# A change to a kernel

A Trainium2 kernel in Tile. Each change is traced through the code before it is run; then its result is given, and at the end why.

## The inputs

From the reference program:

~~~python
D_MODEL = 1024
BATCH = 1
SEQ = 2048
DEPTH = 1
GRID_W = 64
CTX_LEN = 256
N_MIXERS = 4
N_MOD = 6
EPS = 1e-6
FFN_HIDDEN = -(-8 * D_MODEL // (3 * 256)) * 256
GLA_HEADS = 4
GLA_QK = D_MODEL // 2
GLA_VD = D_MODEL
GLA_DK = GLA_QK // GLA_HEADS
GLA_DV = GLA_VD // GLA_HEADS
GLA_RANK = 16
GLA_GATE_NORM = 16.0
GLA_CHUNK = 64
GLA_IN = 2 * GLA_QK + GLA_VD + D_MODEL + 2 * GLA_RANK
HY_SHORT = 3
HY_BANDS = 16
HY_EMB = 1 + 2 * HY_BANDS
HY_FILTER_DIM = 64
HY_DECAY_TARGET = 1e-2
HY_FAST_DECAY = 0.3
HY_SLOW_DECAY = 1.5
ML_HEADS = 4
ML_INNER = 2 * D_MODEL
ML_DH = ML_INNER // ML_HEADS
ML_BLOCK = 4
ML_NBLOCKS = ML_INNER // ML_BLOCK
ML_CONV = 3
ML_CHUNK = 64
S5_GROUP = 16
S5_GROUPS = D_MODEL // S5_GROUP
S5_STATE = 64
S5_DT_MIN = 1e-3
S5_DT_MAX = 1e-1
N_GLA = (DEPTH + 3) // N_MIXERS
N_HY = (DEPTH + 2) // N_MIXERS
N_ML = (DEPTH + 1) // N_MIXERS
N_S5 = DEPTH // N_MIXERS
kernel_name = 'hybrid_gla_hyena_mlstm_s5_trunk'
~~~

The reference program's inputs, by name, type and shape:

~~~text
x: float32 [1, 2048, 1024]
c: float32 [1, 1024]
ctx: float32 [1, 256, 1024]
c_ctx: float32 [1024]
mod_w: float32 [1, 1024, 6144]
mod_b: float32 [1, 6144]
norm_g: float32 [1, 4, 1024]
ffn_w_in: float32 [1, 1024, 5632]
ffn_w_out: float32 [1, 2816, 1024]
gla_w_in: float32 [1, 1024, 3104]
gla_w_gate: float32 [1, 2, 16, 512]
gla_b_gate: float32 [1, 2, 512]
gla_norm_g: float32 [1, 256]
gla_w_out: float32 [1, 1024, 1024]
hy_w_in: float32 [0, 1024, 3072]
hy_conv_w: float32 [0, 3, 3072]
hy_conv_b: float32 [0, 3072]
hy_f_w1: float32 [0, 33, 64]
hy_f_b1: float32 [0, 64]
hy_f_w2: float32 [0, 64, 64]
hy_f_b2: float32 [0, 64]
hy_f_w3: float32 [0, 64, 2048]
hy_f_freq: float32 [0, 64]
hy_f_bias: float32 [0, 1024]
hy_w_out: float32 [0, 1024, 1024]
ml_w_in: float32 [0, 1024, 4096]
ml_conv_w: float32 [0, 3, 2048]
ml_conv_b: float32 [0, 2048]
ml_w_q: float32 [0, 512, 4, 4]
ml_w_k: float32 [0, 512, 4, 4]
ml_w_v: float32 [0, 512, 4, 4]
ml_w_gates: float32 [0, 2, 6144, 8]
ml_b_gates: float32 [0, 2, 8]
ml_norm_g: float32 [0, 2048]
ml_skip: float32 [0, 2048]
ml_w_out: float32 [0, 2048, 1024]
s5_lam_re: float32 [0, 2, 64, 64]
s5_lam_im: float32 [0, 2, 64, 64]
s5_log_dt: float32 [0, 2, 64]
s5_b_re: float32 [0, 64, 64, 16]
s5_b_im: float32 [0, 64, 64, 16]
s5_c_re: float32 [0, 64, 16, 64]
s5_c_im: float32 [0, 64, 16, 64]
s5_d: float32 [0, 1024]
s5_w_glu: float32 [0, 1024, 2048]
~~~

## The kernel

This version passes the check below. Parts that the changes do not touch are left out, as marked.

~~~python
from contextlib import ExitStack
import concourse.bass as bass
from concourse import mybir
from concourse.masks import make_identity
from concourse._compat import with_exitstack
F32 = mybir.dt.float32
F32R = mybir.dt.float32r
I32 = mybir.dt.int32
AF = mybir.ActivationFunctionType
ALU = mybir.AluOpType
PSUM = bass.MemoryType.PSUM
DRAM = bass.MemoryType.DRAM
D = 1024
S = 2048
SC = 256
F = 2816
H = 4
DK = 128
DV = 256
EPS = 1e-6
KT = D // 128
GT = 512
NG = S // GT
NC_ = S // 128
FT = F // 128
NFP = FT // 2
# ... lines 27 to 33 stand in the diff
    cst = ctx.enter_context(tc.tile_pool(name="cst", bufs=1))
    dram = ctx.enter_context(tc.tile_pool(name="dram", bufs=1, space=DRAM))
# ... lines 36 to 42 stand in the diff
    l1_d = [dram.tile([128, D], F32, name=f"l1_d{c}") for c in range(NC_)]
    op_d = [dram.tile([128, D], F32, name=f"op_d{c}") for c in range(NC_)]
    ub_d = [dram.tile([128, D], F32, name=f"ub_d{c}") for c in range(NC_)]
    qb_d = [dram.tile([128, H, 128], F32, name=f"qb_d{c}") for c in range(NC_)]
    ident = cst.tile([128, 128], F32, name="ident")
    make_identity(nc, ident)
    col = cst.tile([128, 100], F32, name="col")
    sync.dma_start(out=col, in_=cols)
    ones = cst.tile([128, 128], F32, name="ones")
    nc.gpsimd.memset(ones, 1.0)
    nhalf = cst.tile([128, 4], F32, name="nhalf")
    nc.gpsimd.memset(nhalf, -0.5)
    mcol = cst.tile([128, 3, 3, KT], F32, name="mcol")
    A_d = [dram.tile([1, D], F32, name=f"A_d{j}") for j in range(2)]
    lnDb = cst.tile([128, NC_ + 2, H, 2], F32, name="lnDb")
    fb = cst.tile([128, NC_, H], F32, name="fb")
    pT = ExitStack()
    tbp = pT.enter_context(tc.tile_pool(name="tbp", bufs=1))
    Tb = tbp.tile([128, H, DV], F32, name="Tb")
    def split(src, hi, lo, e_hi="act"):
        if e_hi == "act":
            nc.scalar.copy(out=hi, in_=src)
        else:
            nc.vector.tensor_copy(out=hi, in_=src)
        nc.vector.tensor_sub(out=lo, in0=src, in1=hi.bitcast(F32))
    def rstd_of(pool, ss, n, width, tag):
        m = pool.tile([128, n], F32, name="m" + tag, tag="m" + tag, bufs=3)
        nc.gpsimd.tensor_scalar(out=m, in0=ss, scalar1=1.0 / width, scalar2=EPS, op0=ALU.mult, op1=ALU.add)
        rs = pool.tile([128, n], F32, name="r" + tag, tag="r" + tag, bufs=3)
        nc.gpsimd.tensor_tensor(out=rs, in0=m, in1=nhalf[:, 0:n], op=ALU.pow)
        return rs
    def mm3(ps, ahi, alo, bhi, blo, start, stop):
        nc.tensor.matmul(out=ps, lhsT=ahi, rhs=bhi, start=start, stop=False)
        nc.tensor.matmul(out=ps, lhsT=ahi, rhs=blo, start=False, stop=False)
        nc.tensor.matmul(out=ps, lhsT=alo, rhs=bhi, start=False, stop=stop)
    def norm_tile(pool, src, rtag):
# ... lines 79 to 81 left out
        rs = rstd_of(pool, ss, 1, float(D), rtag)
        nc.vector.tensor_scalar_mul(out=junk, in0=src, scalar1=rs[:, 0:1])
        return junk
    def transp_mod(psp, ptag, nb, xhs, k, dst, sc, sh):
        n = len(xhs)
        tp = psp.tile([128, 512], F32, name="tp", tag=ptag, bufs=nb)
        for t in range(n):
            nc.tensor.transpose(out=tp[:, 128 * t:128 * t + 128], in_=xhs[t][:, 128 * k:128 * k + 128], identity=ident)
        nc.scalar.activation(out=dst, in_=tp[:, 0:128 * n], func=AF.Identity, scale=sc, bias=sh)
    p1 = ExitStack()
    p1t = ExitStack()
    hk = p1t.enter_context(tc.tile_pool(name="hk", bufs=2, side="right"))
    wp = p1t.enter_context(tc.tile_pool(name="wp", bufs=2, side="right"))
    c1 = p1.enter_context(tc.tile_pool(name="c1", bufs=1))
    hp = p1.enter_context(tc.tile_pool(name="hp", bufs=2))
    def norm_rows(src, nt):
        xhs = []
        for t in range(nt):
            xt = hp.tile([128, D], F32, name="xt", tag="xt", bufs=2)
            sync.dma_start(out=xt, in_=src[128 * t:128 * t + 128, :])
            xhs.append(norm_tile(hp, xt, "a"))
        return xhs
# ... lines 104 to 111 left out
    with tc.tile_pool(name="pro", bufs=1) as pro, tc.tile_pool(name="prop", bufs=1, space=PSUM) as prop:
        pm = [prop.tile([128, 512], F32, name=f"pm{n}") for n in range(3)]
        macc = [pro.tile([128, 512], F32, name=f"macc{a}") for a in range(2)]
        for k in range(KT):
# ... lines 116 to 118 left out
            for n in range(3):
                nc.tensor.matmul(out=pm[n][0:2, :], lhsT=siluT[:, k, :], rhs=mw[:, 512 * n:512 * n + 512],
                                 start=(k == 0), stop=(k == KT - 1))
            for a in range(2):
                if k == 0:
                    nc.vector.tensor_scalar_mul(out=macc[a], in0=mw[:, 1536:2048], scalar1=silu[:, a, 0:1])
                else:
                    nc.vector.scalar_tensor_tensor(out=macc[a], in0=mw[:, 1536:2048], scalar=silu[:, a, k:k + 1], in1=macc[a],
                                                   op0=ALU.mult, op1=ALU.add)
            if k == 4:
                xh_ctx = norm_rows(cx, SC // 128)
        mrow = pro.tile([2, 1536], F32, name="mrow")
        for n in range(3):
            nc.scalar.copy(out=mrow[:, 512 * n:512 * n + 512], in_=pm[n][0:2, :])
        pmc = prop.tile([128, 16, 2], F32, name="pmc")
        pmd = prop.tile([128, 2, 4, 2], F32, name="pmd")
        for n in range(12):
            nc.tensor.transpose(out=pmc[:, n, :], in_=mrow[:, 128 * n:128 * n + 128], identity=ident[0:2, 0:2])
        for a in range(2):
            for n in range(4):
                nc.tensor.matmul(out=pmd[:, a, n, :], lhsT=macc[a][:, 128 * n:128 * n + 128], rhs=ones[:, 0:2], start=True, stop=True)
        for a in range(2):
            nc.vector.tensor_add(out=mcol[:, a, 0, :], in0=pmc[:, 0:8, a], in1=col[:, 16:24])
            nc.vector.tensor_add(out=mcol[:, a, 1, 0:4], in0=pmc[:, 8:12, a], in1=col[:, 24:28])
            nc.vector.tensor_add(out=mcol[:, a, 1, 4:8], in0=pmd[:, a, :, 0], in1=col[:, 28:32])
            nc.vector.scalar_tensor_tensor(out=mcol[:, a, 1, :], in0=mcol[:, a, 1, :], scalar=1.0, in1=col[:, 64:72],
                                           op0=ALU.add, op1=ALU.mult)
    gp = p1.enter_context(tc.tile_pool(name="gp", bufs=1, reuse_waits="tile"))
    ps1 = p1t.enter_context(tc.tile_pool(name="ps1", bufs=1, space=PSUM, reuse_waits="tile"))
    psg = p1.enter_context(tc.tile_pool(name="psg", bufs=1, space=PSUM, reuse_waits="tile", side="right"))
    mask = [c1.tile([128, 128], I32, name=f"mask{z}") for z in range(2)]
    rst = c1.tile([128, 4, 129], F32, name="rst")
    gcs = c1.tile([128, 4, 129], F32, name="gcs")
    nc.gpsimd.memset(rst, 1.0)
# ... lines 153 to 163 stand in the diff
        for z in range(2):
            nc.vector.tensor_copy(out=mask[z], in_=ctf[:, 128 * z:128 * z + 128])
        for z in range(2):
            t1 = hp.tile([128, D], F32, name="t1", tag="xt", bufs=2)
            sync.dma_start(out=t1[:, 0:512], in_=wgate[z])
            nc.vector.tensor_copy(out=wg[z], in_=t1[:, 0:512])
            nc.vector.tensor_sub(out=t1[:, 0:512], in0=t1[:, 0:512], in1=wg[z].bitcast(F32))
            nc.vector.tensor_scalar_mul(out=t1[:, 0:512], in0=t1[:, 0:512], scalar1=col[:, 99:100])
            nc.vector.scalar_tensor_tensor(out=wg[z], in0=wg[z].bitcast(F32), scalar=col[:, 98:99], in1=t1[:, 0:512],
                                           op0=ALU.mult, op1=ALU.add)
    def make_h(xhs, nt, a):
        hi = [hk.tile([128, GT], F32R, name="hhi", tag="hhi", bufs=10) for k in range(KT)]
        lo = [hk.tile([128, GT], F32R, name="hlo", tag="hlo", bufs=10) for k in range(KT)]
# ... lines 177 to 205 stand in the diff
    def evac(dst, src):
        ev[0] += 1
        if ev[0] % 2:
            nc.scalar.copy(out=dst, in_=src)
# ... lines 210 to 276 stand in the diff
        return psg.tile(shape, F32, name=name, tag="ga", bufs=4)
    def gates(g, cp, z):
        d = pairs.setdefault((g, cp), {})
        if z in d:
            return
        i = 1 if g == NG else g % 2
        gc = NC_ if g == NG else 4 * g + 2 * cp
# ... lines 284 to 287 left out
        for hh in range(2):
            pre = gtile([128, 2, 256], "pre")
            for h2 in range(2):
                h = 2 * hh + h2
                nc.tensor.matmul(out=pre[:, h2, :], lhsT=wg[z][:, 128 * h:128 * h + 128],
                                 rhs=glrS[i][:, 256 * cp:256 * cp + 256], start=True, stop=True)
# ... lines 294 to 296 left out
            nc.scalar.activation(out=ab, in_=ab, func=AF.Exp, scale=-1.0)
            nc.scalar.activation(out=ab, in_=ab, func=AF.Ln, bias=1.0)
            nc.vector.scalar_tensor_tensor(out=gcs[:, :, 1:129], in0=pre, scalar=0.0, in1=ab,
                                           op0=ALU.min, op1=ALU.subtract)
            nc.vector.tensor_tensor_scan(out=flat(cs[:, 4 * hh:4 * hh + 4, :]), data0=flat(rst), data1=flat(gcs),
                                         initial=0.0, op0=ALU.mult, op1=ALU.add)
        mid = gp.tile([128, 2 * H, 1], F32, name="mid", tag="mid", bufs=2)
        nc.vector.tensor_scalar_mul(out=mid, in0=cs[:, :, 64:65], scalar1=1.0 / 16)
        nc.vector.scalar_tensor_tensor(out=cs, in0=cs, scalar=1.0 / 16, in1=mid.to_broadcast([128, 2 * H, 129]),
                                       op0=ALU.mult, op1=ALU.subtract)
        lnD = (d["lnDf"] if z == 0 else lnDb[:, gc:gc + 2]).rearrange("p c h j -> p h c j")
# ... lines 308 to 315 left out
    def gla_stages(g, i, c, first):
        is_ctx = g == NG
        gc = (NC_ + c) if is_ctx else 4 * g + c
# ... lines 319 to 340 left out
        def s1():
            e["ks"], e["qs"] = [], []
            for z in range(2):
# ... lines 344 to 346 left out
                B, sg = e["cs"][z][:, :, 1 - z:129 - z], (1.0, -1.0)[z]
# ... lines 348 to 371 left out
        def s2():
# ... lines 373 to 377 left out
                        nc.tensor.matmul(out=sc[:, h, :], lhsT=e["ks"][z][:, h, :], rhs=e["qs"][z][:, h, :], start=True, stop=True)
# ... lines 379 to 386 left out
                    nc.tensor.transpose(out=kt[:, h, :], in_=e["ks"][z][:, h, :], identity=ident)
# ... lines 388 to 391 left out
            if not is_ctx:
# ... lines 393 to 396 left out
                e["ts"] = gp.tile([128, H, DV], F32, name="ts", tag="ts", bufs=1)
                for h in range(H):
                    nc.scalar.activation(out=e["ts"][:, h, :], in_=Tf[:, h, :], func=AF.Copy, scale=e["fz"][:, h:h + 1])
        def s3():
            vhi, vlo = e["vhi"], e["vlo"]
            for z in range(2):
# ... lines 403 to 407 left out
                for hh in range(2):
# ... lines 409 to 414 left out
                    if z == 0:
# ... lines 416 to 418 left out
                            nc.vector.tensor_add(out=Tf[:, hs, :], in0=e["ts"][:, hs, :], in1=U)
                        else:
                            for h2 in range(2):
                                h = 2 * hh + h2
                                nc.vector.scalar_tensor_tensor(out=Tf[:, h, :], in0=Tf[:, h, :], scalar=e["fz"][:, h:h + 1],
                                                               in1=U[:, h2, :], op0=ALU.mult, op1=ALU.add)
                    elif is_ctx and c == 0:
                        nc.scalar.copy(out=Tb[:, hs, :], in_=U)
                    elif is_ctx:
                        nc.scalar.copy(out=ub[:, hs, :], in_=U)
                    else:
                        for h2 in range(2):
                            h = 2 * hh + h2
                            nc.scalar.activation(out=ub[:, h, :], in_=U[:, h2, :], func=AF.Copy, scale=fb[:, gc - 1, h:h + 1])
                if z == 1:
                    if is_ctx and c == 1:
                        fx = gp.tile([128, H], F32, name="fx", tag="fx", bufs=1)
                        nc.vector.tensor_add(out=fx, in0=lnDb[:, NC_ + 1, :, 1], in1=lnDb[:, NC_, :, 0])
                        nc.scalar.activation(out=fx, in_=fx, func=AF.Exp)
                        for h in range(H):
                            nc.vector.scalar_tensor_tensor(out=Tb[:, h, :], in0=ub[:, h, :], scalar=fx[:, h:h + 1],
                                                           in1=Tb[:, h, :], op0=ALU.mult, op1=ALU.add)
                    elif not is_ctx:
                        st.dma_start(out=ub_d[gc], in_=ub.rearrange("p h v -> p (h v)"))
            if is_ctx:
                return
            osb = gp.tile([128, H, DV], F32, name="osb", tag="osb", bufs=1)
            for hh in range(2):
                o = gtile([128, 2, DV], "o")
                for h2 in range(2):
                    h = 2 * hh + h2
                    vs = slice(DV * h, DV * h + DV)
                    mm3(o[:, h2, :], e["phi"][:, h, :], e["plo"][:, h, :], vhi[:, vs], vlo[:, vs], True, False)
                    nc.tensor.matmul(out=o[:, h2, :], lhsT=e["qs"][0][:, h, :], rhs=e["ts"][:, h, :], start=False, stop=True)
                nc.scalar.copy(out=osb[:, 2 * hh:2 * hh + 2, :], in_=o)
# ... lines 454 to 479 stand in the diff
        st8 = {}
        def accum(sg, k0):
            if k0 == 0:
                st8[sg] = mp.tile([128, D], F32, name="acc", tag="acc", bufs=1)
            acc = st8[sg]
            for k in range(k0, k0 + 1):
                mw = mp.tile([128, D], F32, name="xt", tag="xt", bufs=2)
                sync.dma_start(out=mw, in_=modw[128 * k:128 * k + 128, D * sg:D * sg + D])
                if k == 0:
                    nc.vector.tensor_scalar_mul(out=acc, in0=mw, scalar1=silu[:, 0, 0:1])
                else:
                    nc.vector.scalar_tensor_tensor(out=acc, in0=mw, scalar=silu[:, 0, k:k + 1], in1=acc,
                                                   op0=ALU.mult, op1=ALU.add)
        def finish(sg):
            acc = st8[sg]
            if sg in (2, 5):
                j = 0 if sg == 2 else 1
# ... lines 497 to 503 stand in the diff
                sync.dma_start(out=b2, in_=rows[2 * j + 1:2 * j + 2, :].to_broadcast([128, D]))
# ... lines 505 to 511 stand in the diff
                if sg == 4:
                    nc.vector.scalar_tensor_tensor(out=mcol[:, 2, 1, :], in0=mcol[:, 2, 1, :], scalar=1.0,
# ... lines 514 to 527 stand in the diff
    stages = []
    for c in range(2):
        stages += gla_stages(NG, 1, c, c == 0)
    gaps = (2, 2, 1, 1)
    LAST_AT = 12
    mu = []
    for g in range(NG):
        h = hn[0]
        pu = proj_units(g, h, GT)
# ... lines 537 to 539 left out
        if g + 1 < NG:
            for t in range(4):
                extra[17 + t] = lambda t=t: xh_n.extend(norm_rows(x[GT * (g + 1) + 128 * t:GT * (g + 1) + 128 * t + 128, :], 1))
        if g == 1:
            mu = mod_units()
        wait = 0
        is_last = g == NG - 1
        if is_last:
            tail = pu[-3:]
            pu = pu[:-3]
        for i, u in enumerate(pu):
            u()
            if not is_last and i + 1 == nq:
                for c in range(4):
# ... lines 554 to 561 stand in the diff
                        stages.pop(0)()
                    for f in slots.get(i + 1 - LAST_AT, ()):
                        f()
                elif stages:
                    stages.pop(0)()
            else:
                wait -= 1
                if stages and wait <= 0:
                    ph = (len(stages) - 1) % 4
                    stages.pop(0)()
                    wait = gaps[3 - ph]
            if g == NG - 2 and i + 1 == len(pu):
                slots = {}
                for c in range(4):
                    for z, f in enumerate(gla_stages(g + 1, (g + 1) % 2, c, False)):
                        slots.setdefault(2 * c + z, []).append(f)
        if g + 1 < NG:
            hn[0] = make_h(xh_n, 4, 0)
    p1.close()
    last_exp = last["exp"]
    p2 = ExitStack()
    p2t = ExitStack()
    sp = p2.enter_context(tc.tile_pool(name="sp", bufs=2, reuse_waits="tile"))
    c2 = p2.enter_context(tc.tile_pool(name="c2", bufs=1, reuse_waits="tile"))
    ps2 = p2t.enter_context(tc.tile_pool(name="ps2", bufs=1, space=PSUM, reuse_waits="tile", side="right"))
    wo = {}
    def load_wo(ks, pool, spool):
        for k in ks:
            wo[k] = [pool.tile([128, D], F32R, name=f"wo_{n}{k}") for n in ("hi", "lo")]
# ... lines 591 to 610 stand in the diff
                sync.dma_start(out=ub.rearrange("p h v -> p (h v)"), in_=ub_d[gc])
            qb = sp.tile([128, H, 128], F32, name="qb2", tag="qb2", bufs=3)
            sync.dma_start(out=qb, in_=qb_d[gc])
# ... lines 614 to 621 stand in the diff
                    nc.scalar.activation(out=E[0][:, h, :], in_=Tb[:, h, :], func=AF.Copy, scale=fb[:, gc, h:h + 1])
            e["q"], e["s"] = qb, E[0]
            if gc:
                nxt = sp.tile([128, H, DV], F32, name="E", tag="E", bufs=3)
                for h in range(H):
                    nc.vector.scalar_tensor_tensor(out=nxt[:, h, :], in0=E[0][:, h, :], scalar=fb[:, gc - 1, h:h + 1],
                                                   in1=ub[:, h, :], op0=ALU.mult, op1=ALU.add)
                E[0] = nxt
        def b1():
            op = e["op"]
            ss = sp.tile([128, H], F32, name="ssh", tag="ssh", bufs=3)
            on = sp.tile([128, H, DV], F32, name="on", tag="on", bufs=2)
            for hh in range(2):
                o = ps2.tile([128, 2, DV], F32, name="o2", tag="pa", bufs=4)
                for h2 in range(2):
                    h = 2 * hh + h2
                    nc.tensor.matmul(out=o[:, h2, :], lhsT=e["q"][:, h, :], rhs=e["s"][:, h, :], start=True, stop=True)
                hs = slice(2 * hh, 2 * hh + 2)
                nc.vector.tensor_add(out=op[:, hs, :], in0=o, in1=op[:, hs, :])
                for h2 in range(2):
                    h = 2 * hh + h2
# ... lines 643 to 671 stand in the diff
                e["y"] = sq.tile([128, D], F32, name="y2", tag="y2", bufs=2)
                e["ss2"] = sq.tile([128, 2], F32, name="ss2", tag="ss2", bufs=2)
                e["py"] = []
            ns = slice(512 * n, 512 * n + 512)
            py = ps2y.tile([128, 512], F32, name="py", tag="py", bufs=4)
            for k in range(KT):
                mm3(py, ohi[:, k, :], olo[:, k, :], wo[k][0][:, ns], wo[k][1][:, ns], k == 0, k == KT - 1)
            nc.scalar.activation(out=e["y"][:, ns], in_=py, func=AF.Square, accum_out=e["ss2"][:, n:n + 1])
            e["py"].append(py)
        def b4(xhs):
            y, ss2, pys = e["y"], e["ss2"], e["py"]
            xt = sq.tile([128, D], F32, name="xt2", tag="xt2", bufs=2)
            sync.dma_start(out=xt, in_=x[128 * gc:128 * gc + 128, :])
            sst = sq.tile([128, 1], F32, name="sst", tag="sst", bufs=2)
            nc.gpsimd.tensor_tensor(out=sst, in0=ss2[:, 0:1], in1=ss2[:, 1:2], op=ALU.add)
            rs = rstd_of(sq, sst, 1, float(D), "y")
            for n in range(2):
                ns = slice(512 * n, 512 * n + 512)
                nc.vector.scalar_tensor_tensor(out=y[:, ns], in0=pys[n], scalar=rs[:, 0:1], in1=A2[:, ns],
                                               op0=ALU.mult, op1=ALU.mult)
# ... lines 692 to 698 stand in the diff
        def hmod(k):
            hf = sq.tile([128, GT], F32, name="hf2", tag="hf2", bufs=4)
            transp_mod(ps2, "pa", 4, xhs, k, hf, mcol[:, 2, 1, k:k + 1], mcol[:, 2, 0, k:k + 1])
            return hf
        def first(k):
            st.dma_start(out=Td[P1 if k < 4 else P2][k % 4], in_=hmod(k))
        def second(k):
            eng = nc.gpsimd if g else nc.vector
            bl = sq.tile([128, D], F32, name="bl", tag="xt2", bufs=2)
            b11, b21 = bl[:, 0:GT], bl[:, GT:D]
# ... lines 709 to 711 left out
            st.dma_start(out=Td[P3][k], in_=b22)
            def comb(i, out, x, y):
                eng.tensor_tensor(out=out, in0=x, in1=y, op=ALU.subtract)
                st.dma_start(out=Td[i][k], in_=out)
            comb(P5, b11, b12, b11)
            comb(P7, b12, b22, b12)
            t2 = sq.tile([128, GT], F32, name="t2", tag="hf2", bufs=4)
            comb(P6, t2, b22, b11)
            comb(P4, b21, b21, t2)
        if n1:
            return [lambda k=k: first(k) for k in range(KT)]
        return [lambda k=k: second(k) for k in range(4)]
    order = list(range(NC_ - 1, -1, -1))
    bk = [back(gc) for gc in order]
    with tc.issue_after(last_exp):
# ... lines 727 to 744 stand in the diff
    c2b = p2.enter_context(tc.tile_pool(name="c2b", bufs=1, reuse_waits="tile", side="right"))
    ps2y = p2.enter_context(tc.tile_pool(name="ps2y", bufs=1, space=PSUM, reuse_waits="tile"))
# ... lines 747 to 753 stand in the diff
        bk[i][3](0)
        if i + 1 < NC_:
            bk[i + 1][2]()
        if i + 2 < NC_:
            bk[i + 2][1]()
        bk[i][3](1)
        if i + 3 < NC_:
            bk[i + 3][0]()
        for _ in range(3 if gc // 4 % 2 == 0 else 2):
            if pend:
                pend.pop(0)()
        bk[i][4](xhs[gc // 4])
        if gc % 4 == 0:
            pend += h2_units(gc // 4, xhs[gc // 4][::-1])
# ... lines 768 to 780 left out
    def load_T(p, i):
        pool = hL if i in (P1, P2, P6) else hR
        t = pool.tile([128, 4, 2, GT], F32R, name=f"T{i}", tag=f"T{i}", bufs=1)
        for k in range(4):
            raw = t[:, k, 1, :].bitcast(F32)
# ... lines 786 to 807 left out
    class Feat:
# ... lines 809 to 836 left out
        def product(self, i):
            src = self.block(i)
# ... lines 839 to 854 left out
            for k in range(4):
                ks = slice(128 * k, 128 * k + 128)
# ... lines 857 to 916 left out
    rA = p4.enter_context(tc.tile_pool(name="rA", bufs=1, reuse_waits="tile"))
    y4 = p4.enter_context(tc.tile_pool(name="y4", bufs=1, reuse_waits="tile"))
    rC = p4.enter_context(tc.tile_pool(name="rC", bufs=1, reuse_waits="tile"))
    ps4 = {"W": p4.enter_context(tc.tile_pool(name="ps4", bufs=1, space=PSUM, reuse_waits="tile")),
           "X": p4.enter_context(tc.tile_pool(name="ps4x", bufs=1, space=PSUM, reuse_waits="tile", side="right"))}
    count = {"ar": 0, "wr": 0}
    def slot(tag):
        i = count[tag] % 14
        count[tag] += 1
        pool, sfx, nb = (rA, "", 5) if i < 5 else (rC, "2", 9)
# ... lines 927 to 929 left out
    def ring(tag, src):
        t = slot(tag)
        raw = t[:, 1, :].bitcast(F32)
        sync.dma_start(out=raw, in_=src)
        nc.scalar.copy(out=t[:, 0, :], in_=raw)
        nc.vector.tensor_sub(out=t[:, 1, :], in0=raw, in1=t[:, 0, :].bitcast(F32))
        return t
    def w2_block(i, fp):
        if i not in (P1, P2, P3):
            return ring("wr", W_d[i][fp])
        half, nn = {P1: (0, 0), P2: (1, 0), P3: (1, 1)}[i]
        raw = rA.tile([128, 512], F32, name="wraw", tag="wraw", bufs=4)
        sync.dma_start(out=raw, in_=w2[fp + NFP * half, :, 512 * nn:512 * nn + 512])
        t = slot("wr")
        nc.scalar.copy(out=t[:, 0, :], in_=raw)
# ... lines 945 to 952 left out
    def finish(y, ss, gc):
        l1 = y4.tile([128, D], F32, name="l14", tag="l14", bufs=2)
        sync.dma_start(out=l1, in_=l1_d[gc])
        nc.gpsimd.tensor_tensor(out=ss[:, 2:3], in0=ss[:, 0:1], in1=ss[:, 1:2], op=ALU.add)
        rs = rstd_of(y4, ss[:, 2:3], 1, float(D), "z")
        nc.vector.scalar_tensor_tensor(out=y, in0=y, scalar=rs[:, 0:1], in1=l1, op0=ALU.mult, op1=ALU.add)
        st.dma_start(out=out[128 * gc:128 * gc + 128, :], in_=y)
    def out_group(p, tx, tw, last):
        lo, hi = slice(0, 512), slice(512, 1024)
# ... lines 962 to 967 left out
        for i in CHAIN:
# ... lines 969 to 976 left out
            def post(j):
# ... lines 978 to 980 left out
                elif i == P2:
                    nc.vector.tensor_add(out=y0[j][:, lo], in0=y0[j][:, lo], in1=ps)
                    square(y0[j], 0, s0[j], y0[j][:, lo])
                    scale5(y0[j], 0, y0[j][:, lo])
                elif i == P6:
                    nc.scalar.copy(out=y1[j][:, lo], in_=ps)
                elif i == P7:
                    nc.scalar.copy(out=y1[j][:, hi], in_=ps)
                elif i == P5:
                    nc.vector.tensor_add(out=y1[j][:, hi], in0=y1[j][:, hi], in1=ps)
                    square(y1[j], 1, s1[j], y1[j][:, hi])
                    scale5(y1[j], 1, y1[j][:, hi])
                elif i == P4:
                    nc.vector.tensor_add(out=y1[j][:, lo], in0=y1[j][:, lo], in1=ps)
                    square(y1[j], 0, s1[j], y1[j][:, lo])
                    scale5(y1[j], 0, y1[j][:, lo])
                    finish(y1[j], s1[j], 4 * (2 * p) + j)
                else:
                    square(y0[j], 1, s0[j], ps)
                    scale5(y0[j], 1, ps)
                    finish(y0[j], s0[j], 4 * (2 * p + 1) + j)
# ... lines 1002 to 1008 left out
                for fp in range(NFP):
                    a, w = ring("ar", S_d[p][i][fp]), w2_block(i, fp)
                    for j in range(4):
                        mm(j, fp, a, w)
                        if fp == NFP - 1:
                            post(j)
# ... lines 1015 to 1021 stand in the diff
    a = {}
    a["x"] = np.ascontiguousarray(i["x"][0])
    a["cx"] = np.ascontiguousarray(i["ctx"][0])
    a["modw"] = np.ascontiguousarray(i["mod_w"][0])
    mb = i["mod_b"][0]
    ng = i["norm_g"][0]
    sel = np.zeros((2, 128), f)
# ... lines 1029 to 1031 left out
    a["cols"] = np.ascontiguousarray(np.concatenate(
        [i["c"][0].reshape(8, 128), i["c_ctx"].reshape(8, 128), mb.reshape(48, 128), ng.reshape(32, 128),
         i["gla_norm_g"][0].reshape(2, 128), sel], axis=0).T)
    a["rows"] = np.ascontiguousarray(np.stack([mb[2 * D:3 * D], ng[1], mb[5 * D:6 * D], ng[3]]))
    t = np.arange(128)
    tp = t[:, None]
    cs = np.zeros((128, 256), f)
    cs[:, 0:128] = -(tp <= t[None]).astype(f)
    cs[:, 128:256] = -(tp >= t[None]).astype(f)
    a["consts"] = cs
    w = i["gla_w_in"][0]
# ... lines 1043 to 1053 stand in the diff
            wg[z, 32 * r + 16 * z:32 * r + 16 * z + 16] = i["gla_w_gate"][0, z]
        wg[z, 96] = i["gla_b_gate"][0, z]
        wg[z, 97] = i["gla_b_gate"][0, z]
    a["wgate"] = wg
    a["wout"] = np.ascontiguousarray(i["gla_w_out"][0])
    w1 = i["ffn_w_in"][0]
    a["w1"] = np.ascontiguousarray(np.stack([colp(w1[:, 0:F]), colp(w1[:, F:])], axis=1).reshape(2 * FT, 128, 1024))
    a["w2"] = np.ascontiguousarray(i["ffn_w_out"][0].reshape(FT, 128, D))
    return a
def kernel(**inputs):
    import numpy as np
# ... lines 1065 to 1067 left out
    inputs = {n: np.asarray(v) for n, v in inputs.items()}
    arrays = _layout(inputs)
    nc = bacc.Bacc("TRN2", target_bir_lowering=False, num_devices=1)
    args = [nc.dram_tensor(n, arrays[n].shape, mybir.dt.from_np(arrays[n].dtype), kind="ExternalInput").ap()
            for n in _ORDER]
    args.append(nc.dram_tensor("out_0_dram", (S, D), F32, kind="ExternalOutput").ap())
    with tile.TileContext(nc) as tc:
        trunk(tc, *args)
    r = run_bass_kernel_spmd(nc, [arrays], core_ids=[0])
    return r.results[0]["out_0_dram"].reshape(1, S, D)
~~~

## The check

Each version is built for the chip and then run in the instruction-level simulator with its race detector on. The run must end, and the outputs must be finite and agree with the reference within bounds. A version can fail by a data race, a semaphore race, a deadlock, NaN or inf, wrong values, a read of memory that it has not written, or a refusal by the build. The simulator fills memory that was never written with NaN and refuses most reads of bytes that still belong to an earlier tile. Tile gives a tile its slot at its first write; tiles of one tag take their slots in the order in which the code first writes them, while other ready work may be reordered; a deadlock over slots is found when the kernel is built. The race detector takes semaphore waits and drains, with what follows from them, as order. Queue order serves between TensorE's matmuls and transposes, except in the row-tile case below; on another engine it does not order a compute instruction's write after an earlier compute instruction's read, whatever the distance. It also counts as data races, when nothing orders them, two engines on one PSUM bank and 32-partition quadrant, reads included; two matmuls from different row tiles of one tiling mode into one bank and quadrant; and two Pool instructions in which different Q7 cores both read or both write the same 16 partitions, the cores being counted from each operand's start partition. A wait on an engine's compute instruction covers its earlier compute instructions. Most reads of SBUF or PSUM bytes last written under another tensor's name are refused, padding included.

## Change 1, to the kernel above

~~~diff
--- before.py
+++ after.py
@@ -27,7 +27,7 @@
 P1, P2, P3, P4, P5, P6, P7 = range(7)
 CHAIN = (P1, P2, P6, P7, P5, P4, P3)
 @with_exitstack
-def trunk(ctx, tc, x, cx, modw, cols, rows, consts, wqkr, wv, wvg, wgate, wout, w1, w2, out):
+def trunk(ctx, tc, x, cx, modw, cols, rows, consts, wqk, wvr, wgl, wgate, wout, w1, w2, out):
     nc = tc.nc
     sync = nc.sync
     st = nc.sync
@@ -36,7 +36,7 @@
     q_d = [dram.tile([H, 128, GT], F32, name=f"q_d{g}") for g in range(NG)]
     k_d = [dram.tile([H, 128, GT], F32, name=f"k_d{g}") for g in range(NG + 1)]
     v_d = [dram.tile([4, 128, D], F32, name=f"v_d{g}") for g in range(NG + 1)]
-    r_d = [dram.tile([KT, 128, GT], F32, name=f"r_d{g}") for g in range(NG)]
+    r_d = [dram.tile([128, D], F32, name=f"r_d{c}") for c in range(NC_)]
     T_d = [[dram.tile([4, 128, GT], F32, name=f"T_d{p}{i}") for i in range(7)] for p in range(2)]
     S_d = [[dram.tile([NFP, 128, GT], F32, name=f"S_d{p}{i}") for i in range(7)] for p in range(2)]
     W_d = [dram.tile([NFP, 128, 512], F32, name=f"W_d{i}") for i in range(7)]
@@ -153,11 +153,18 @@
     nc.gpsimd.memset(rst[:, :, 0:1], 0.0)
     nc.gpsimd.memset(gcs[:, :, 0:1], 0.0)
     Tf = gp.tile([128, H, DV], F32, name="Tf")
-    glt = [c1.tile([128, 128], F32R, name=f"glt{i}") for i in range(4)]
-    for i in range(4):
-        nc.vector.tensor_copy(out=glt[i][:, 96:128], in_=ones[:, 0:32])
+    wgs = c1.tile([128, KT, 64], F32R, name="wgs")
     glrS = [c1.tile([128, GT], F32R, name=f"glrS{i}") for i in range(2)]
+    for i in range(2):
+        nc.vector.tensor_copy(out=glrS[i][96:128, :].rearrange("p (a t) -> p a t", a=4),
+                              in_=ones[96:128, :].unsqueeze(1).to_broadcast([32, 4, 128]))
     wg = [c1.tile([128, 512], F32R, name=f"wg{z}") for z in range(2)]
+    def load_wgl():
+        t1 = hp.tile([128, D], F32, name="t1", tag="xt", bufs=2)
+        sync.dma_start(out=t1[:, 0:256], in_=wgl)
+        raw = t1[:, 0:256].rearrange("p (k c) -> p k c", k=KT)
+        nc.vector.tensor_copy(out=wgs[:, :, 0:32], in_=raw)
+        nc.vector.tensor_sub(out=wgs[:, :, 32:64], in0=raw, in1=wgs[:, :, 0:32].bitcast(F32))
     def load_consts():
         ctf = hp.tile([128, D], F32, name="ctf", tag="xt", bufs=2)
         sync.dma_start(out=ctf[:, 0:256], in_=consts)
@@ -177,29 +184,14 @@
         n = 128 * nt
         for k in range(KT):
             hf = hp.tile([128, GT], F32, name="hf", tag="hf", bufs=2)
-            transp_mod(ps1, "tp", 2, xhs, k, hf[:, 0:n], mcol[:, a, 1, k:k + 1], mcol[:, a, 0, k:k + 1])
+            transp_mod(ps1, "pj", 4, xhs, k, hf[:, 0:n], mcol[:, a, 1, k:k + 1], mcol[:, a, 0, k:k + 1])
             split(hf[:, 0:n], hi[k][:, 0:n], lo[k][:, 0:n], "dve")
         return hi, lo
-    def load_vg(src):
-        w = wp.tile([128, 4, 288], F32, name="wfg", tag="wf", bufs=2)
+    def load_w(src):
+        w = wp.tile([128, D], F32, name="wf", tag="wf", bufs=2)
         sync.dma_start(out=w, in_=src)
-        hi = wp.tile([128, 4, 320], F32R, name="whig", tag="whi", bufs=3)
-        lo = wp.tile([128, 4, 256], F32R, name="wlog", tag="wlo", bufs=3)
-        nc.scalar.copy(out=hi[:, :, 0:288], in_=w)
-        nc.vector.tensor_sub(out=lo, in0=w[:, :, 0:256], in1=hi[:, :, 0:256].bitcast(F32))
-        nc.vector.tensor_sub(out=hi[:, :, 288:320], in0=w[:, :, 256:288], in1=hi[:, :, 256:288].bitcast(F32))
-        return hi, lo
-    def load_w(src, tag, wpool, width=1024):
-        nb = 5 if tag else 3
-        if wpool is wp:
-            w = wpool.tile([128, 1152], F32, name="wf", tag="wf", bufs=2)[:, 0:width]
-            sync.dma_start(out=w, in_=src)
-            hi = wpool.tile([128, 1280], F32R, name="whi", tag="whi", bufs=3)[:, 0:width]
-        else:
-            w = wpool.tile([128, width], F32, name="wf" + tag, tag="wf" + tag, bufs=2)
-            sync.dma_start(out=w, in_=src)
-            hi = wpool.tile([128, width], F32R, name="whi" + tag, tag="whi" + tag, bufs=nb)
-        lo = wpool.tile([128, width], F32R, name="wlo" + tag, tag="wlo" + tag, bufs=nb)
+        hi = wp.tile([128, D], F32R, name="whi", tag="whi", bufs=3)
+        lo = wp.tile([128, D], F32R, name="wlo", tag="wlo", bufs=3)
         split(w, hi, lo)
         return hi, lo
     ev = [0]
@@ -210,67 +202,49 @@
         else:
             nc.vector.tensor_copy(out=dst, in_=src)
     def col_proj(src, h, n, dst):
-        whi, wlo = load_w(src, "", wp)
-        ps = ps1.tile([128, 512], F32, name="pj", tag="pj", bufs=2)
+        whi, wlo = load_w(src)
+        ps = ps1.tile([128, 512], F32, name="pj", tag="pj", bufs=4)
         for k in range(KT):
             mm3(ps[:, 0:n], whi[:, 128 * k:128 * k + 128], wlo[:, 128 * k:128 * k + 128], h[0][k][:, 0:n], h[1][k][:, 0:n],
                 k == 0, k == KT - 1)
-        sb = hk.tile([128, GT], F32, name="stg", tag="stg", bufs=2)
+        sb = hk.tile([128, GT], F32, name="stg", tag="stg", bufs=4)
         evac(sb[:, 0:n], ps[:, 0:n])
         st.dma_start(out=dst, in_=sb[:, 0:n])
-    def proj_v(h, g, dq, tp, cache):
-        if dq not in cache or g == NG - 1:
-            cache[dq] = [load_w(wv[dq, kh], "", wp) for kh in range(2)]
-        pieces = cache[dq]
-        ps = ps1.tile([128, 2, 256], F32, name="pj", tag="pj", bufs=2)
-        for t2 in range(2):
-            t = 2 * tp + t2
-            for k in range(KT):
-                whi, wlo = pieces[k // 4]
-                ks = slice(256 * (k % 4), 256 * (k % 4) + 256)
-                mm3(ps[:, t2, :], h[0][k][:, 128 * t:128 * t + 128], h[1][k][:, 128 * t:128 * t + 128],
-                    whi[:, ks], wlo[:, ks], k == 0, k == KT - 1)
-        sb = hk.tile([128, 2, 256], F32, name="stg", tag="stg", bufs=2)
-        evac(sb, ps)
-        for t2 in range(2):
-            st.dma_start(out=v_d[g][2 * tp + t2, :, 256 * dq:256 * dq + 256], in_=sb[:, t2, :])
-        if dq == 1:
-            while turns:
-                turns.pop(0)()
-    turns = []
-    def proj_vg(h, g, tp, cache):
-        if 0 not in cache or g == NG - 1:
-            cache[0] = [load_vg(wvg[kh]) for kh in range(2)]
-        pieces = cache[0]
+    held = [False]
+    def token_units(g, h, c, tiles, dst):
+        ps = []
+        step = 1 if len(tiles) == 4 else 2
+        def unit(p0):
+            held[0] = p0 + step < 4
+            if p0 == 0:
+                ps.extend(ps1.tile([128, 512], F32, name="pj", tag="pj", bufs=4) for t in tiles)
+            for p in range(p0, p0 + step):
+                whi, wlo = load_w(wvr[c, p])
+                for j, t in enumerate(tiles):
+                    for k2 in range(2):
+                        k, ks, ts = 2 * p + k2, slice(512 * k2, 512 * k2 + 512), slice(128 * t, 128 * t + 128)
+                        mm3(ps[j], h[0][k][:, ts], h[1][k][:, ts], whi[:, ks], wlo[:, ks], k == 0, k == KT - 1)
+                    if p == 3:
+                        sb = hk.tile([128, GT], F32, name="stg", tag="stg", bufs=4)
+                        evac(sb, ps[j])
+                        st.dma_start(out=dst(t), in_=sb)
+        return [lambda p0=p0: unit(p0) for p0 in range(0, 4, step)]
+    def glr_unit(g, h, n):
         i = 1 if g == NG else g % 2
-        sb = hk.tile([128, 2, 256], F32, name="stg", tag="stg", bufs=2)
-        for t2 in range(2):
-            t = 2 * tp + t2
-            ps = ps1.tile([128, 512], F32, name="pj", tag="pj", bufs=2)
-            for k in range(KT):
-                whi, wlo = pieces[k // 4]
-                hhi = h[0][k][:, 128 * t:128 * t + 128]
-                hlo = h[1][k][:, 128 * t:128 * t + 128]
-                ops = [(320, hhi, whi), (256, hhi, wlo), (288, hlo, whi)]
-                if k == KT - 1:
-                    ops = ops[1:] + ops[:1]
-                for j, (n, a, w) in enumerate(ops):
-                    nc.tensor.matmul(out=ps[:, 0:n], lhsT=a, rhs=w[:, k % 4, 0:n], start=(k == 0 and j == 0),
-                                     stop=(k == KT - 1 and j == 2))
-            evac(sb[:, t2, :], ps[:, 0:256])
-            gs = hk.tile([128, 32], F32, name="gs", tag="gs", bufs=2)
-            nc.vector.tensor_copy(out=gs, in_=ps[:, 288:320])
-            nc.vector.tensor_add(out=gs, in0=ps[:, 256:288], in1=gs)
-            nc.vector.tensor_copy(out=glt[2 * (tp % 2) + t2][:, 0:32], in_=gs)
-            nc.vector.tensor_copy(out=glt[2 * (tp % 2) + t2][:, 64:96], in_=gs)
-            nc.vector.tensor_sub(out=glt[2 * (tp % 2) + t2][:, 32:64], in0=gs, in1=glt[2 * (tp % 2) + t2][:, 0:32].bitcast(F32))
-            st.dma_start(out=v_d[g][t, :, 0:256], in_=sb[:, t2, :])
-        def turn():
-            tps = ps1.tile([128, 512], F32, name="tpg", tag="tp", bufs=2)
-            for t2 in range(2):
-                nc.tensor.transpose(out=tps[:, 128 * t2:128 * t2 + 128], in_=glt[2 * (tp % 2) + t2].bitcast(F32), identity=ident)
-            nc.vector.tensor_copy(out=glrS[i][:, 256 * tp:256 * tp + 256], in_=tps[:, 0:256])
-        turns.append(turn)
+        ps = ps1.tile([128, 512], F32, name="pj", tag="pj", bufs=4)
+        for k in range(KT):
+            nc.tensor.matmul(out=ps[0:64, 0:n], lhsT=wgs[:, k, :], rhs=h[0][k][:, 0:n], start=k == 0, stop=False,
+                             skip_group_check=True)
+            nc.tensor.matmul(out=ps[0:32, 0:n], lhsT=wgs[:, k, 0:32], rhs=h[1][k][:, 0:n], start=False, stop=k == KT - 1,
+                             skip_group_check=True)
+        g2, m, c = (hk.tile([128, GT], F32, name=x, tag="stg", bufs=4) for x in ("g2", "gm", "gc"))
+        nc.scalar.copy(out=g2[0:64, 0:n], in_=ps[0:64, 0:n])
+        for j in range(3):
+            sync.dma_start(out=m[32 * j:32 * j + 32, 0:n], in_=g2[0:32, 0:n])
+            sync.dma_start(out=c[32 * j:32 * j + 32, 0:n], in_=g2[32:64, 0:n])
+        nc.vector.tensor_add(out=m[0:96, 0:n], in0=m[0:96, 0:n], in1=c[0:96, 0:n])
+        nc.vector.tensor_copy(out=glrS[i][0:96, 0:n], in_=m[0:96, 0:n])
+        nc.vector.tensor_sub(out=glrS[i][32:64, 0:n], in0=m[32:64, 0:n], in1=glrS[i][32:64, 0:n].bitcast(F32))
     prev = {"lnDf": None}
     pair, pairs = {}, {}
     def gtile(shape, name):
@@ -454,26 +428,26 @@
             st.dma_start(out=op_d[gc], in_=osb.rearrange("p h v -> p (h v)"))
         return [s0, s1, s2, s3]
     def proj_units(g, h, n):
-        u = []
-        cache = {}
-        for hd in range(H):
-            u.append(lambda hd=hd: col_proj(wqkr[4 + hd], h, n, k_d[g][hd][:, 0:n]))
-        uq = [lambda hd=hd: col_proj(wqkr[hd], h, n, q_d[g][hd]) for hd in range(H)]
+        nt = n // 128
+        half = lambda c: slice(512 * (c % 2), 512 * (c % 2) + 512)
+        def v_units(c, tiles):
+            return token_units(g, h, c, tiles, lambda t: v_d[g][t, :, half(c)])
+        def r_units(c, tiles):
+            return token_units(g, h, c, tiles, lambda t: r_d[4 * g + t][:, half(c)])
+        u = [lambda hd=hd: col_proj(wqk[4 + hd], h, n, k_d[g][hd][:, 0:n]) for hd in range(H)]
+        uq = [lambda hd=hd: col_proj(wqk[hd], h, n, q_d[g][hd]) for hd in range(H)]
         if g == NG - 1:
             u += uq
-            for tp in range(2):
-                for dq in range(4):
-                    u.append(lambda dq=dq, tp=tp: proj_v(h, g, dq, tp, cache) if dq else proj_vg(h, g, tp, cache))
+            v = [w for tp in range(2) for c in range(2) for w in v_units(c, (2 * tp, 2 * tp + 1))]
+            r = [w for tp in (1, 0) for c in (2, 3) for w in r_units(c, (2 * tp, 2 * tp + 1))]
         else:
-            for dq in range(4):
-                for tp in range(n // 256):
-                    u.append(lambda dq=dq, tp=tp: proj_v(h, g, dq, tp, cache) if dq else proj_vg(h, g, tp, cache))
-            if g != NG:
-                u += uq
-        if g != NG:
-            for j in range(KT):
-                u.append(lambda j=j: col_proj(wqkr[8 + j], h, GT, r_d[g][j]))
-        return u
+            v = [w for c in range(2) for w in v_units(c, range(nt))]
+            r = [w for c in (2, 3) for w in r_units(c, range(nt))] if g != NG else []
+        v0 = v[0]
+        v[0] = lambda: (glr_unit(g, h, n), v0())
+        if g == NG - 1:
+            return u + v + r
+        return u + v + uq + r if g != NG else u + v
     def mod_units():
         mp = hp
         us = []
@@ -497,7 +471,7 @@
                 b1 = mp.tile([128, D], F32, name="xt", tag="xt", bufs=2)
                 sync.dma_start(out=b1, in_=rows[2 * j:2 * j + 1, :].to_broadcast([128, D]))
                 for n in range(2):
-                    ps = ps1.tile([128, 512], F32, name="pj", tag="pj", bufs=2)
+                    ps = ps1.tile([128, 512], F32, name="pj", tag="pj", bufs=4)
                     nc.tensor.matmul(out=ps, lhsT=ones, rhs=acc[:, 512 * n:512 * n + 512], start=True, stop=True)
                     nc.vector.tensor_add(out=b1[:, 512 * n:512 * n + 512], in0=ps, in1=b1[:, 512 * n:512 * n + 512])
                 b2 = mp.tile([128, D], F32, name="xt", tag="xt", bufs=2)
@@ -505,7 +479,7 @@
                 nc.vector.tensor_mul(out=b1, in0=b1, in1=b2)
                 st.dma_start(out=A_d[j], in_=b1[0:1, :])
             else:
-                ps = ps1.tile([128, KT, 2], F32, name="pj", tag="pj", bufs=2)
+                ps = ps1.tile([128, KT, 2], F32, name="pj", tag="pj", bufs=4)
                 for k in range(KT):
                     nc.tensor.matmul(out=ps[:, k, :], lhsT=acc[:, 128 * k:128 * k + 128], rhs=ones[:, 0:2], start=True, stop=True)
                 nc.vector.tensor_add(out=mcol[:, 2, sg - 3, :], in0=ps[:, :, 0], in1=col[:, 16 + 8 * sg:24 + 8 * sg])
@@ -514,14 +488,16 @@
                                                    in1=col[:, 80:88], op0=ALU.add, op1=ALU.mult)
         for sg in (2, 3, 4, 5):
             for k0 in range(KT):
-                us.append(lambda sg=sg, k0=k0: accum(sg, k0))
-            us.append(lambda sg=sg: finish(sg))
+                us.append((False, lambda sg=sg, k0=k0: accum(sg, k0)))
+            us.append((True, lambda sg=sg: finish(sg)))
         return us
     h = make_h(xh_ctx, SC // 128, 1)
     pu = proj_units(NG, h, SC)
     for i, u in enumerate(pu):
         if i == 6:
             hn = [make_h(norm_rows(x[0:GT, :], 4), 4, 0)]
+        if i == 0:
+            load_wgl()
         if i == 6:
             load_consts()
         u()
@@ -554,8 +530,8 @@
                     stages += gla_stages(g, g % 2, c, False)
             if i in extra:
                 extra[i]()
-            if mu and i >= 1:
-                mu.pop(0)()
+            if mu and i >= 1 and not (mu[0][0] and held[0]):
+                mu.pop(0)[1]()
             if is_last:
                 if i + 1 >= LAST_AT:
                     while stages:
@@ -591,20 +567,18 @@
         for k in ks:
             w = spool.tile([128, D], F32, name="wof", tag="xt2", bufs=2)
             sync.dma_start(out=w, in_=wout[128 * k:128 * k + 128, :])
-            split(w, *wo[k])
+            g = col[:, 96 + k % 2:97 + k % 2]
+            nc.scalar.activation(out=wo[k][0], in_=w, func=AF.Copy, scale=g)
+            nc.vector.scalar_tensor_tensor(out=wo[k][1], in0=w, scalar=g, in1=wo[k][0].bitcast(F32),
+                                           op0=ALU.mult, op1=ALU.subtract)
     E = {}
     def back(gc):
         e = {}
-        def rload(zs=(0, 1)):
-            if "rt" not in e:
-                e["rt"] = sp.tile([128, KT, 128], F32, name="rt", tag="rt", bufs=3)
-            rt = e["rt"]
-            src = r_d[gc // 4][:, :, 128 * (gc % 4):128 * (gc % 4) + 128].rearrange("k p t -> p k t")
-            ks = slice(4 * zs[0], 4 * zs[-1] + 4)
-            sync.dma_start(out=rt[:, ks, :], in_=src[:, ks, :])
-            if len(zs) == 1:
-                with tc.issue_after(last_exp):
-                    nc.scalar.activation(out=rt[:, ks, :], in_=rt[:, ks, :], func=AF.Silu)
+        def silu_r():
+            e["rt"] = sp.tile([128, H, DV], F32, name="rt", tag="rt", bufs=3)
+            sync.dma_start(out=e["rt"].rearrange("p h v -> p (h v)"), in_=r_d[gc])
+            with tc.issue_after(last_exp):
+                nc.scalar.activation(out=e["rt"], in_=e["rt"], func=AF.Silu)
         def b0():
             if gc:
                 ub = sp.tile([128, H, DV], F32, name="ub2", tag="ub2", bufs=2)
@@ -614,8 +588,7 @@
             op = sp.tile([128, H, DV], F32, name="op2", tag="op2", bufs=3)
             sync.dma_start(out=op.rearrange("p h v -> p (h v)"), in_=op_d[gc])
             e["op"] = op
-            if gc < NC_ - 2:
-                rload()
+            silu_r()
             if gc == NC_ - 1:
                 E[0] = sp.tile([128, H, DV], F32, name="E", tag="E", bufs=3)
                 for h in range(H):
@@ -643,29 +616,23 @@
                     nc.scalar.activation(out=on[:, h, :], in_=op[:, h, :], func=AF.Square, accum_out=ss[:, h:h + 1])
             rs = rstd_of(sp, ss, H, float(DV), "h")
             for h in range(H):
-                nc.vector.tensor_scalar_mul(out=on[:, h, :], in0=op[:, h, :], scalar1=rs[:, h:h + 1])
+                nc.vector.scalar_tensor_tensor(out=on[:, h, :], in0=op[:, h, :], scalar=rs[:, h:h + 1], in1=e["rt"][:, h, :],
+                                               op0=ALU.mult, op1=ALU.mult)
             e["on"] = on
-            if gc < NC_ - 2:
-                nc.scalar.activation(out=e["rt"], in_=e["rt"], func=AF.Silu)
         def mk_o():
             p = c2 if gc % 2 else c2b
             e["o"] = [p.tile([128, KT, 128], F32R, name=n, tag=n, bufs=1) for n in ("ohi", "olo")]
-        def b2(zs=(0, 1)):
-            on, rt = e["on"], e["rt"]
-            if "o" not in e:
-                mk_o()
+        def b2():
+            on = e["on"]
+            mk_o()
             ohi, olo = e["o"]
-            for kh in zs:
+            for kh in range(2):
                 ks = slice(4 * kh, 4 * kh + 4)
                 tp = ps2.tile([128, 4, 128], F32, name="tp2", tag="pa", bufs=4)
                 for k4 in range(4):
                     k = 4 * kh + k4
                     nc.tensor.transpose(out=tp[:, k4, :], in_=on[:, k // 2, 128 * (k % 2):128 * (k % 2) + 128], identity=ident)
-                for j in range(2):
-                    nc.vector.scalar_tensor_tensor(out=rt[:, 4 * kh + j:4 * kh + 4:2, :], in0=tp[:, j:4:2, :],
-                                                   scalar=col[:, 96 + j:97 + j], in1=rt[:, 4 * kh + j:4 * kh + 4:2, :],
-                                                   op0=ALU.mult, op1=ALU.mult)
-                split(rt[:, ks, :], ohi[:, ks, :], olo[:, ks, :], "dve")
+                split(tp, ohi[:, ks, :], olo[:, ks, :])
         def b3(n):
             ohi, olo = e["o"]
             if n == 0:
@@ -692,7 +659,7 @@
             (nc.vector if gc == 0 else nc.gpsimd).tensor_tensor(out=y, in0=y, in1=xt, op=ALU.add)
             st.dma_start(out=l1_d[gc], in_=y)
             xhs.append(norm_tile(sq, y, "b"))
-        return [b0, b1, b2, b3, b4, rload]
+        return [b0, b1, b2, b3, b4]
     def h2_units(g, xhs):
         p, n1 = divmod(g, 2)
         Td = T_d[p]
@@ -727,18 +694,12 @@
         nc.scalar.preload_act_table_set("silu_and_others")
     bk[0][0]()
     load_wo(range(0, 4), c2, c2)
-    bk[0][5]((0,))
     tail[0]()
     bk[0][1]()
     bk[1][0]()
-    bk[1][5]((0,))
     tail[1]()
-    bk[0][2]((0,))
     bk[1][1]()
-    for u in tail[2:]:
-        u()
-    bk[0][5]((1,))
-    bk[1][5]((1,))
+    tail[2]()
     bk[2][0]()
     p1t.close()
     sq = p2t.enter_context(tc.tile_pool(name="sq", bufs=2, reuse_waits="tile", side="right"))
@@ -747,7 +708,7 @@
     load_wo(range(4, KT), c2b, sq)
     A2 = sq.tile([128, D], F32, name="A2", tag="A2", bufs=1)
     sync.dma_start(out=A2, in_=A_d[0].to_broadcast([128, D]))
-    bk[0][2]((1,))
+    bk[0][2]()
     pend = []
     xhs = {g: [] for g in range(NG)}
     for i, gc in enumerate(order):
@@ -1015,7 +976,7 @@
     out_group(1, "X", "W", False)
     out_group(0, "W", "X", True)
     p4.close()
-_ORDER = ["x", "cx", "modw", "cols", "rows", "consts", "wqkr", "wv", "wvg", "wgate", "wout", "w1", "w2"]
+_ORDER = ["x", "cx", "modw", "cols", "rows", "consts", "wqk", "wvr", "wgl", "wgate", "wout", "w1", "w2"]
 def _layout(i):
     import numpy as np
     f = np.float32
@@ -1043,11 +1004,10 @@
     def colp(m):
         n = m.shape[1] // 128
         return m.reshape(8, 128, n, 128).transpose(2, 1, 0, 3).reshape(n, 128, 1024)
-    a["wqkr"] = np.ascontiguousarray(np.concatenate([colp(w[:, 0:1024]), colp(w[:, 2048:3072])], axis=0))
-    a["wv"] = np.ascontiguousarray(
-        w[:, 1024:2048].reshape(2, 4, 128, 4, 256).transpose(3, 0, 2, 1, 4).reshape(4, 2, 128, 1024))
-    gl = w[:, 3072:3104].reshape(2, 4, 128, 32).transpose(0, 2, 1, 3)
-    a["wvg"] = np.ascontiguousarray(np.concatenate([a["wv"][0].reshape(2, 128, 4, 256), gl], axis=3))
+    a["wqk"] = np.ascontiguousarray(colp(w[:, 0:1024]))
+    a["wvr"] = np.ascontiguousarray(
+        w[:, 1024:3072].reshape(4, 2, 128, 4, 512).transpose(3, 0, 2, 1, 4).reshape(4, 4, 128, 1024))
+    a["wgl"] = np.ascontiguousarray(w[:, 3072:3104].reshape(8, 128, 32).transpose(1, 0, 2).reshape(128, 256))
     wg = np.zeros((2, 128, 512), f)
     for z in range(2):
         for r in range(3):
~~~

### Trace

1. Hunks in order.
- `trunk` signature and `_ORDER`: `wqkr, wv, wvg` become `wqk, wvr, wgl`.
- `r_d`: 16 DRAM tiles of [128, D].
- Constants: `glt` goes; `wgs` [128, 8, 64] F32R comes; rows 96:128 of `glrS` are filled with ones; `load_wgl` uses tag "xt".
- `make_h`: its `transp_mod` moves from tag "tp" (2 banks) to tag "pj" (4 banks).
- Loaders: `load_w` at width 1024.
- `col_proj`: "pj" 4, "stg" 4.
- `token_units` replaces `proj_v`; `glr_unit` replaces `proj_vg`; `held` is added.
- `proj_units` is reordered; `mod_units` entries become pairs; `load_wgl` is called at i == 0.
- Back part: `load_wo` folds in the gain, `silu_r` replaces `rload`, `b1` and `b2` change, the tail interleave changes.
- `_layout`: new arrays.

2. Layout. `wvr` from `w[:, 1024:3072].reshape(4, 2, 128, 4, 512).transpose(3, 0, 2, 1, 4)` is indexed [c][p], with partition = row in the block and columns (k2, 512). `token_units` uses k = 2p + k2 and `ks = slice(512 * k2, ...)`. These agree. c = 0, 1 are v and c = 2, 3 are r, so `half(c)` is 0 or 512. `wgl` is [128, (k, 32)], as `raw` views it.

3. Gate projection. At k = 0 the first matmul writes `ps[0:64]` with start, clearing quadrants 0 and 1, then sets their bits. The second, on `ps[0:32]` with start False, adds in quadrant 0. Does a later matmul clear them? Only k = 0 has start, so no. Rows 0:32 hold hi·hi + hi·lo and rows 32:64 hold lo·hi, and their sum is the value wanted.

DMAs copy these into `m` and `c` at 0, 32 and 64; rows 0:96 of both are written, and only those are read. `glrS` becomes hi, lo, hi, ones, the order the old `glt` columns gave. The subtraction has both inputs starting at partition 32. Three "stg" tiles are live out of four.

4. PSUM space. `ps1` had "tp" 2 + "pj" 2, and now has "pj" 4. With the 4 of `psg` that makes 8. SBUF: wf saves 2 × 512 B, whi saves 3 × 1024 B, and stg adds 2 × 2048 B, which cancels. `glt` gives back 2048 B, which `wgs` takes, and `gs` goes. Space is no issue.

5. Unit counts. The groups below the last have 4 + 8 + 4 + 8 = 24 as before, ctx 4 + 4 = 8 as before, and the last 4 + 4 + 8 + 8 = 24. `nq` is set in a line left out, but the counts it could depend on have not moved.

6. Four banks held across units. For a full group `unit(0)` takes all four "pj" banks until p == 3. Can something between take a fifth? `finish` would, but `not (mu[0][0] and held[0])` stops it: held is True after p0 = 0, 1, 2 and False after 3. In group 1 the accums take i = 1..8, and the finish moves from 9 to 11; then 12..19, and the finish moves from 20 to 23. Group 2 repeats this, so all 36 are done. `extra` entries only call `norm_rows`, with no PSUM.

7. `make_h` is the other "pj" user. Where is it called? Once before the ctx units, for the ctx `h`, then at the end of a group, after all units, and also in the ctx loop: `if i == 6: hn = [make_h(norm_rows(x[0:GT, :], 4), 4, 0)]`, before `u()` of unit 6. ctx units: 0–3 are k; 4 and 5 are v, c = 0 (p0 = 0, 2); 6 and 7 are v, c = 1. At i == 6, c = 0 has reached p == 3, so its two banks can be evacuated. No bank is held by an open group, but units 6 and 7 are still to come.

8. Which h tiles are live there? `hi` has tag "hhi" with `bufs=10`, `lo` likewise. The ctx `h` holds 8 of 10. Unit 6 reads `h[0][k]` for k = 0..3 and unit 7 for k = 4..7, so no ctx tile is released until unit 6 has run. Two slots are free for the new `make_h`.

9. Run that `make_h` by hand.
- k = 0, 1: transposes into "pj", activation into `hf` (2 slots), split into hi and lo slots 9 and 10. These complete and free their bank and `hf`.
- k = 2: bank taken, `hf` written; the split writes `hi[2]`, which needs an eleventh "hhi" slot, so it must have a ctx tile released. `hf` stays held.
- k = 3: the same, holding the second `hf`.
- k = 4: transposed into a bank; its activation needs a third `hf` and stops, so the bank stays held.
- k = 5, 6, 7: three more banks, held behind k = 4.
The held "pj" banks are now those of k = 4, 5, 6, 7: four of four.

10. Does unit 6 get a bank? It makes two "pj" tiles, written in code after the eight "pj" tiles of `make_h`. Tiles of one tag are first written in code order, so the scheduler cannot let unit 6 go ahead. The cycle is: unit 6's first matmul waits for a bank; the bank waits for the activation of k = 4; that waits for `hf`; `hf` waits for the split of k = 2; that waits for a ctx "hhi" slot; that waits for unit 6's matmuls.

Did the old code escape? There the transposes had tag "tp" with 2 banks, and unit 6 took "pj" of its own, so its matmuls could be scheduled past the blocked transposes. The shared tag removes that. No other `hf` or "hhi" capacity appears: `bufs=2` and `bufs=10` are printed.

11. Could reordering break the cycle? Other ready work may move, but every link is a slot of fixed count, and ctx `h` has no earlier release: `token_units` for c = 1 is its last reader. The cycle therefore stands on every schedule.

12. Remaining places. In the last group tail = c = 2 second half and c = 3 both halves of tp = 0. `bk[0]` and `bk[1]` read `r_d[15]` and `r_d[14]`, from tp = 1, written before; `bk[2]` reads `r_d[13]` after `tail[2]`. `b2` splits from PSUM: the copy on ScalarE, then the subtraction with a single PSUM input, ordered through `hi`. The gain folded into `wo[k]` uses column 96 + k % 2, the row block's own. No fault here.

13. Weighing. Values, space and DRAM order close. One finding is left: the slot cycle through "pj", "hf" and "hhi" at i == 6, with no spare bank. It should be met while the kernel is being scheduled, before any run. The forecast is a deadlock; the doubt is whether the allocator finds a slot that the printed counts do not show.

Verdict before the run: it deadlocks (chance of passing: 10 in 100).

### Result

The version deadlocked.

~~~text
DeadlockException: Deadlock detected!
Tile hhi_746 (needed by I-785, InstTensorCopy from kernel.py::66) is waiting for a slot of tag 'hhi' (without tag= or offset=, a tile's tag is its name) of pool 'hk' (bufs=10); all of that tag's slots are held by hhi_382, hhi_383, hhi_384, hhi_385, hhi_386, hhi_387, hhi_388, hhi_389, hhi_744, hhi_745.
Tile hf_796 (needed by I-802, InstActivation from kernel.py::90) is waiting for a slot of tag 'hf' (without tag= or offset=, a tile's tag is its name) of pool 'hp' (bufs=2); all of that tag's slots are held by hf_778, hf_787.
Tile pj_848 (needed by I-856, InstMatmult from kernel.py::75) is waiting for a slot of tag 'pj' (without tag= or offset=, a tile's tag is its name) of pool 'ps1' (bufs=4); all of that tag's slots are held by tp_797, tp_806, tp_815, tp_824.
Tile whi_906 (needed by I-908, InstTensorCopy from kernel.py::64) is waiting for a slot of tag 'whi' (without tag= or offset=, a tile's tag is its name) of pool 'wp' (bufs=3); all of that tag's slots are held by whi_852, whi_870, whi_888.
Tile wf_1015 (needed by I-1016, InstDMACopy from kernel.py::192) is waiting for a slot of tag 'wf' (without tag= or offset=, a tile's tag is its name) of pool 'wp' (bufs=2); all of that tag's slots are held by wf_904, wf_928.
Tile xt_3115 (needed by I-3116, InstDMACopy from kernel.py::461) is waiting for a slot of tag 'xt' (without tag= or offset=, a tile's tag is its name) of pool 'hp' (bufs=2); all of that tag's slots are held by xt_3068, xt_3076.
If the tiles on a line above must be live at the same time, raise bufs= for their tag or give some of them another tag.
  line 1034, in kernel: with tile.TileContext(nc) as tc:
~~~

## Trying a fix

Steps 7 to 10 of the trace found this. In the message, `hhi_746` waits on ten slots (`hhi_382` to `hhi_389`, `hhi_744`, `hhi_745`), `hf_796` on `hf_778` and `hf_787`, and `pj_848` on `tp_797`, `tp_806`, `tp_815`, `tp_824`, all of tag "pj". The `whi`, `wf` and `xt` lines queue behind these.

~~~diff
--- before.py
+++ after.py
@@ -496,5 +496,5 @@
     for i, u in enumerate(pu):
         if i == 6:
-            hn = [make_h(norm_rows(x[0:GT, :], 4), 4, 0)]
+            xh_0 = norm_rows(x[0:GT, :], 4)
         if i == 0:
             load_wgl()
@@ -502,4 +502,5 @@
             load_consts()
         u()
+    hn = [make_h(xh_0, 4, 0)]
     stages = []
     for c in range(2):
~~~

Every context unit now takes its "pj" banks before `make_h` transposes group 0. Units 6 and 7 can finish, release the context `hhi` and `hlo` tiles, and let the splits and `hf` drain. No tile or byte is added, and the norms and `load_consts` keep their code order. The group loop already calls `make_h` after its units. The remaining risk is a fault in the new gate path, token units or tail that the build-time deadlock hid; the printed counts show none. Chance of passing: 80 in 100.

The patched version passed the check.

The run confirms that the build orders the patched version and that it passes the check, though it was not run on a chip. The patch cures the fault: both "v" units with c = 1 now come before `make_h` in the order of tag "pj". It gives up placing group 0's `make_h` among the context units. The call at the end of the group loop already follows its units and needs no mend.

## Why change 1 failed

The rule is Tile's: tiles of one tag are first written in the order in which the code writes them, so when the readers of earlier tiles stall and every slot stays held, a later tile of that tag waits too, even if its own inputs are ready. Before the change the same early call of `make_h` was harmless, because its transposes used tag "tp" and unit 6 could take "pj" past them.

On a chip. The build stops while the instructions are being ordered, so no program exists and nothing reaches a chip.

The trace in hindsight. Steps 7 to 10 decided it: the holders in the message are the ones that step 9 predicted. Step 6 rests partly on the left-out start of `extra`, and step 5 leaves `nq` to a left-out line. The result settles step 13's doubt: the allocator found no other slot. The trace named no second fault, and none showed once the first was gone. The patched version keeps the code that steps 2, 3, 4, 6 and 12 examined, and it passed the check.

To carry over. When two uses are merged under one tag, list the tag's first writes in code order and check whether the readers of earlier tiles can stall with every slot of the tag held, waiting on slots that are released only after a later user of that tag has run.
